# A change to a kernel

A Trainium2 kernel in raw Bass. Each change is traced through the code before it is run; then its result is given, and at the end why.

## The inputs

From the reference program:

~~~python
D_MODEL = 1024
BATCH = 1
SEQ = 512
DEPTH = 1
DEC_BATCH = 1
DEC_SEQ = 64
PAST_LEN = 256
CHUNK = 64
QBLOCK = 128
HEAD_DIM = 64
A_HEADS = 8
A_KV_HEADS = 2
IDX_HEADS = 8
IDX_DIM = 64
B_HEADS = 4
TOPK_MAX = 256
D_FF = -(-8 * D_MODEL // (3 * 256)) * 256
ROPE_THETA = 10000.0
EPS = 1e-6
A_WIDTH = A_HEADS * HEAD_DIM
A_KV_WIDTH = A_KV_HEADS * HEAD_DIM
IDX_Q_WIDTH = IDX_HEADS * IDX_DIM
B_QK_WIDTH = B_HEADS * 2 * HEAD_DIM
B_V_WIDTH = B_HEADS * 2 * HEAD_DIM
IN_SPLITS = (A_WIDTH, A_KV_WIDTH, A_KV_WIDTH, IDX_Q_WIDTH, IDX_DIM, IDX_HEADS,
             B_QK_WIDTH, B_QK_WIDTH, B_V_WIDTH, D_MODEL, D_MODEL)
IN_COLS = sum(IN_SPLITS)
SPLIT_POINTS = tuple(sum(IN_SPLITS[:i + 1]) for i in range(len(IN_SPLITS) - 1))
IDX_SCALE = (IDX_HEADS * IDX_DIM) ** -0.5
ATTN_SCALE = HEAD_DIM ** -0.5
kernel_name = 'hybrid_dsa_diff_stream_encoder_step'
_drawn_inputs = setup_inputs
def setup_inputs(seed: int = 0) -> dict:
    key = jax.random.key(seed)
    ks = jax.random.split(key, 32)
    D = D_MODEL
    def nrm(k, shape, scale):
        return jax.random.normal(k, shape, jnp.float32) * scale
    return {
        'x_prompt': nrm(ks[0], (BATCH, SEQ, D), 1.0),
        'x_sample': nrm(ks[1], (DEC_BATCH, DEC_SEQ, D), 1.0),
        'cache_a_k': nrm(ks[2], (DEPTH, DEC_BATCH, PAST_LEN, A_KV_HEADS, HEAD_DIM), 1.0),
        'cache_a_v': nrm(ks[3], (DEPTH, DEC_BATCH, PAST_LEN, A_KV_HEADS, HEAD_DIM), 1.0),
        'cache_idx_k': nrm(ks[4], (DEPTH, DEC_BATCH, PAST_LEN, IDX_DIM), 1.0),
        'cache_b_k': nrm(ks[5], (DEPTH, DEC_BATCH, PAST_LEN, B_HEADS, 2, HEAD_DIM), 1.0),
        'cache_b_v': nrm(ks[6], (DEPTH, DEC_BATCH, PAST_LEN, B_HEADS, 2 * HEAD_DIM), 1.0),
        'c_prompt': nrm(ks[7], (BATCH, D), 1.0),
        'c_sample': nrm(ks[8], (DEC_BATCH, D), 1.0),
        'w_ada': nrm(ks[9], (DEPTH, D, 6 * D), 0.5 * D ** -0.5),
        'b_ada': nrm(ks[10], (DEPTH, 6 * D), 0.02),
        'g_pre_mix': 1.0 + nrm(ks[11], (DEPTH, D), 0.05),
        'g_post_mix': 1.0 + nrm(ks[12], (DEPTH, D), 0.05),
        'g_pre_ffn': 1.0 + nrm(ks[13], (DEPTH, D), 0.05),
        'g_post_ffn': 1.0 + nrm(ks[14], (DEPTH, D), 0.05),
        'w_in': nrm(ks[15], (DEPTH, D, IN_COLS), D ** -0.5),
        'lam_q1': nrm(ks[16], (DEPTH, HEAD_DIM), 0.1),
        'lam_k1': nrm(ks[17], (DEPTH, HEAD_DIM), 0.1),
        'lam_q2': nrm(ks[18], (DEPTH, HEAD_DIM), 0.1),
        'lam_k2': nrm(ks[19], (DEPTH, HEAD_DIM), 0.1),
        'w_o_a': nrm(ks[20], (DEPTH, A_WIDTH, D), A_WIDTH ** -0.5),
        'w_o_b': nrm(ks[21], (DEPTH, B_V_WIDTH, D), B_V_WIDTH ** -0.5),
        'w_out': nrm(ks[22], (DEPTH, D, D), D ** -0.5),
        'w_gate': nrm(ks[23], (DEPTH, D, D_FF), D ** -0.5),
        'w_up': nrm(ks[24], (DEPTH, D, D_FF), D ** -0.5),
        'w_down': nrm(ks[25], (DEPTH, D_FF, D), D_FF ** -0.5),
    }
def setup_inputs(seed=0):
    import zlib
    import numpy as np
    out = dict(_drawn_inputs(seed))
    spreads = {}
    factors = {'g_post_mix': 3.707, 'g_pre_ffn': 2.902, 'g_post_ffn': 3.882}
    for name, (base, spread) in spreads.items():
        noise = np.random.default_rng([zlib.crc32(name.encode()), seed]).standard_normal(out[name].shape)
        drawn = base * np.exp(spread * noise) if base else spread * noise
        out[name] = __import__('jax').numpy.asarray(drawn.astype(out[name].dtype))
    for name, factor in factors.items():
        out[name] = (out[name] * factor).astype(out[name].dtype)
    return out
~~~

## The kernel

This version passes the check below. Parts that the changes do not touch are left out, as marked.

~~~python
import math
from contextlib import ExitStack
import numpy as np
import concourse.bass as bass
from concourse import mybir
F32 = mybir.dt.float32
F32R = mybir.dt.float32r
ALU = mybir.AluOpType
ACT = mybir.ActivationFunctionType
AX = mybir.AxisListType
P = 128
D = 1024
KC = D // P
NS, NP_ = 64, 512
T = NS + NP_
HALF = T // 2
PAST = 256
KEYS = PAST + T
HD = 64
FF = 2816
FC = FF // P
AW, AKV, IQ, IH = 512, 128, 512, 8
BW = 512
TOPK_P, TOPK_S = min(256, NP_ // 4), min(256, (PAST + NS) // 4)
VW = AKV + BW
VWI = VW + IH
# ... lines 27 to 37 left out
NKEY = [PAST + NS, P, 2 * P, 3 * P, 4 * P]
# ... lines 39 to 42 left out
ROUNDS = [TOPK_S // 8, 0] + [TOPK_P // 8] * 3
MBOFF = [sum(NKEY[:i]) for i in range(5)]
# ... lines 45 to 65 stand in the diff
    return ch
CH = plan()
C_OUT = len(CH)
C_GU = C_OUT + KC
C_DN = C_GU + 2 * FC
AT = {c: i for i, c in enumerate(CH)}
# ... lines 72 to 74 left out
KT_AT = {c: i for i, c in enumerate(KTILES)}
N_KI = ROPE_AT[("qi", 3)] + 1
# ... lines 77 to 87 stand in the diff
    for c, values in zip(ROPES[:N_KI], ((), (0, 1, 2), (3, 4, 5), (6, 7), ())):
        last = project(c, last, values)
    s += [("split", c) for c in last] + [("vload",)]
# ... lines 91 to 122 left out
    load = [sum(2.0 if CH[c] in KT_AT else 0.8 for c in split_in[u]) for u in range(20)]
# ... lines 124 to 129 left out
        cut = (len(fill[u]) + 1) // 2
# ... lines 131 to 145 left out
        for part, half in ((fill[u][:cut], 0), (fill[u][cut:], 1)):
# ... lines 147 to 163 left out
def build(nc, a, o):
    with ExitStack() as ctx:
# ... lines 166 to 179 left out
        cstat, _ = sb("cstat", [P, KC * 4 + P - 4], F32R)
        cs4 = cstat[:, 0:KC * 4].rearrange("p (k f) -> p k f", f=4)
        row, _ = sb("row", [P, 512])
        ident, _ = sb("ident", [P, P])
        ones, _ = sb("ones", [P, P])
        ada, _ = sb("ada", [P, 48, 2])
        bada, _ = sb("bada", [P, 48, 2])
        gains, _ = sb("gains", [P, 4, KC])
        gs, _ = sb("gs", [P, 2, KC, 2])
        gg, _ = sb("gg", [P, 2, KC, 2])
        ct, _ = sb("ct", [P, KC, 2])
        cf, _ = sb("cf", [P, KC, 2])
        hmask, _ = sb("hmask", [P, 2])
# ... lines 193 to 205 left out
        raw, _ = sb("raw", [P, RAW, 1024])
        rawd, _ = sb("rawd", [P, 2, BLK_DOWN * P], where=raw_off)
        off_whi = at["x"]
        whi, _ = sb("whi", [P, RING, 1024], F32R)
        off_wlo = at["x"]
        wlo, _ = sb("wlo", [P, RING, 1024], F32R)
# ... lines 212 to 216 left out
        hh, e1 = sb("hh", [P, KC, T], F32R)
        hl, _ = sb("hl", [P, KC, T], F32R)
# ... lines 219 to 226 left out
        ki, e = sb("ki", [P, 2, 2, KEYS], F32R, n)
# ... lines 228 to 251 left out
        raw0, n = sb("raw0", [P, RAW0, 1024], F32, A0)
        assert n <= e
        sq0, n = sb("sq0", [P, KC, T], F32, e)
        assert n <= v_off
        xt, n = sb("xt", [P, KC, T], F32, v_off)
        lamv, n = sb("lamv", [P, 4, HD], F32, n)
        acc0, n = sb("acc0", [P, T], F32, n)
        hf0, n = sb("hf0", [P, 3, T], F32, n)
        rstd0, n = sb("rstd0", [P, T], F32, n)
        rms0, n = sb("rms0", [P, T], F32, n)
# ... lines 262 to 272 left out
        rawa, n = sb("rawa", [P, RAW_A, 1024], F32, n)
        ahi, n = sb("ahi", [P, RING_A, 1024], F32R, n)
        alo, n = sb("alo", [P, RING_A, 1024], F32R, n)
# ... lines 276 to 298 left out
        lg = pb("lg", [P, 2, 512])
        tb = pb("tb", [P, 512])
        pvb = pb("pvb", [P, 512])
        def sem(name):
            return ctx.enter_context(nc.semaphore(name))
        c_in, misc_in, trig_in, vcache_in = sem("c_in"), sem("misc_in"), sem("trig_in"), sem("vcache_in")
        xres_in = sem("xres_in")
# ... lines 306 to 312 stand in the diff
        k_out = [sem(f"k_out{i}") for i in range(len(KTILES))]
        vp_out, vs_out = sem("vp_out"), sem("vs_out")
        y_out = sem("y_out")
        g_out = [sem(f"g_out{i}") for i in range(2)]
        g_in = [sem(f"g_in{i}") for i in range(2)]
# ... lines 318 to 324 stand in the diff
        down_used = sem("down_used")
        pj_full = sem("pj_full")
        pj_act = sem("pj_act")
        pj_dve = sem("pj_dve")
        consts = sem("consts")
        c_silu, c_hi, c_lo = sem("c_silu"), sem("c_hi"), sem("c_lo")
        ada_sb, ada_cols, ada_done = sem("ada_sb"), sem("ada_cols"), sem("ada_done")
        sq_ready, rstd_ready, xr_dve, xr_pool = sem("sq_ready"), sem("rstd_ready"), sem("xr_dve"), sem("xr_pool")
        hf_ready, h_hi, h_lo = sem("hf_ready"), sem("h_hi"), sem("h_lo")
        mod_ready, zs_ready, zc_ready = sem("mod_ready"), sem("zs_ready"), sem("zc_ready")
# ... lines 335 to 345 left out
        ysq_ready, acc_ready, acc_zero = sem("ysq_ready"), sem("acc_ready"), sem("acc_zero")
# ... lines 347 to 354 left out
        tile_of = {}
# ... lines 356 to 359 left out
        tile("A", "stat0")
        for s in SCHED:
            if s[0] == "end":
                tile("A", s[1])
            elif s[0] == "v":
                tile("A", ("v", s[1]))
# ... lines 366 to 382 left out
        def taken(n, who):
            return takers[:n + 1].count(who)
        def pj_free(pe, n):
            if n >= 2:
                who = takers[n - 2]
                pe.wait_ge(pj_act if who == "A" else pj_dve, taken(n - 2, who))
        SPANS = ((1, 0, NS), (0, NS, T))
        HALF_SPANS = (((1, 0, NS), (0, NS, HALF)), ((0, HALF, T),))
        def two(ap):
            return ap.rearrange("p (a b) -> p a b", a=2)
# ... lines 393 to 411 stand in the diff
                if k == 0:
                    eng.wait_ge(down_used, d + 1)
                    return
                tile = T_DN + d
            elif c >= C_GU:
# ... lines 417 to 425 stand in the diff
                tile = tile_of[c]
            eng.wait_ge(pj_full, full(tile) if turns is None else turns * chunks + full(tile))
        def slot_free(eng, c):
            if c >= RING:
                wait_used(eng, c - RING)
        def wait_x1(eng, n, kc):
            if kc in RES_POOL:
                eng.wait_ge(x1_pool, n * len(RES_POOL) + RES_POOL.index(kc) + 1)
# ... lines 434 to 448 left out
        def rope_dst_free(eng, c):
# ... lines 450 to 460 left out
            elif name == "qa":
                eng.wait_ge(qk_ready, 5 * (3 + j))
# ... lines 463 to 466 left out
            return ROPE_AT[("qb", g)] if g < 4 else ROPE_AT[("qa", g - 4)]
        block = ctx.enter_context(nc.Block())
# ... lines 469 to 480 stand in the diff
                    src = a["w_s"][S_OUT + c - C_OUT]
                else:
                    src = a["w_s"][W_ROW[name]]
                sp.dma_start(raw[:, raw_slot(c), :], src).then_inc(raw_in[raw_slot(c)], 16)
            def load_v(k):
                if k >= RAW_V:
                    sp.wait_ge(wv_lo, k - RAW_V + 1)
                sp.dma_start(rawv[:, k % RAW_V, :], a["w_v"][k]).then_inc(rawv_in[k % RAW_V], 16)
# ... lines 489 to 496 stand in the diff
                sp.dma_start(gates[d % 2][:, :, :], g_raw[d]).then_inc(g_in[d % 2], 16)
            def load_keys(k):
                r = ROPE_AT[k]
                if r >= 2:
                    sp.wait_ge(rope_hi, r - 1)
                    sp.wait_ge(rope_lo, r - 1)
                    if ROPES[r - 2] in KT_AT:
# ... lines 504 to 520 stand in the diff
                    load_keys(KTILES[0])
# ... lines 522 to 528 left out
                if i == 0:
# ... lines 530 to 535 left out
                    load_ada(0)
# ... lines 537 to 543 stand in the diff
                        load_gates(i + 1)
                if c - 2 > AT[KTILES[0]] and c - 2 < C_OUT and CH[c - 2] in KT_AT:
                    load_keys(CH[c - 2])
            wait_used(sp, AT[("gb", KC - 1)])
            sp.dma_start(xres[:, :, :], a["xT"]).then_inc(xres_in, 16)
# ... lines 549 to 574 left out
        def _(act):
            def hi(c):
                wait_raw(act, c)
                slot_free(act, c)
                act.activation(whi[:, slot(c), :], raw_of(c), ACT.Copy).then_inc(w_hi, 1)
# ... lines 580 to 583 left out
            act.activation(cf[:, :, :], ct[:, :, :], ACT.Silu).then_inc(c_silu, 1)
# ... lines 585 to 617 stand in the diff
                n, r = tile_of[c], ROPE_AT[CH[c]]
                act.wait_ge(pj_full, full(n))
                if r == 0:
                    act.wait_ge(h_lo, KC)
# ... lines 622 to 626 left out
            def rope_split(c):
# ... lines 628 to 631 left out
                if name in KT_AT:
# ... lines 633 to 635 left out
                    dst = kz_of(name)
# ... lines 637 to 659 left out
            for s in SCHED:
# ... lines 661 to 688 left out
                elif s[0] == "exp":
# ... lines 690 to 696 left out
                    for m in range(2):
                        src = lg[:, m, 0:NKEY[t]] if diff else ee[:, u % 3, m, 0:NKEY[t]]
                        ins = act.activation(ee[:, u % 3, m, 0:NKEY[t]], src, ACT.Exp, bias=nmx[:, u, m:m + 1],
                                             scale=-1.0, accum_out=esum[:, u, m:m + 1])
# ... lines 701 to 713 left out
                elif s[0] == "bnorm":
                    squares(19)
                    act.wait_ge(osq_ready, 20)
                    act.activation(orms[:, :], osq[:, :], ACT.Sqrt, bias=eps[:, 0:1], scale=1.0 / P)\
                       .then_inc(on_rms, 1)
            for out_sem in (vp_out, vs_out, *k_out):
                act.wait_ge(out_sem, 16)
# ... lines 721 to 731 stand in the diff
                    act.wait_ge(pj_dve, taken(tile_of[("otr", 3)], "D"))
# ... lines 733 to 754 left out
            def gained(n, d, h):
                for w, c0, c1 in HALF_SPANS[h]:
                    ins = act.activation(ymix[:, d, c0:c1], pj[n % 2][:, h, c0 - h * HALF:c1 - h * HALF], ACT.Copy,
                                         scale=gg[:, 1, d, w:w + 1])
# ... lines 759 to 764 left out
            def last_tile(n, d, h):
# ... lines 766 to 770 left out
                act.activation(rms3[:, h * HALF:(h + 1) * HALF], pj[tile_of["stat3"] % 2][:, h, 0:HALF], ACT.Sqrt,
                               bias=eps[:, 0:1], scale=1.0 / D).then_inc(rms3_ready, 1)
# ... lines 773 to 792 left out
            def gu(i, t0, n_tiles):
                for t in range(t0, t0 + n_tiles):
                    n = T_GU + 2 * t
                    act.wait_ge(pj_full, i * 6 + full(n))
                    if t:
                        act.wait_ge(pj_dve, i * 3 + taken(n - 1, "D"))
                    act.activation(two(sg[:, :]), pj_view(n), ACT.Silu).then_inc(pj_act, 1)
                    if t == FC - 1:
                        hi_down(0, 0)
# ... lines 802 to 808 stand in the diff
                    act.activation(fh[:, bass.ds(i * 3 + t, 1), :].rearrange("p a n -> p (a n)"),
# ... lines 810 to 824 left out
        def _(pool):
            pool.memset(cstat[:, :].bitcast(F32), 0.0).then_inc(consts, 1)
            pool.memset(ones[:, :], 1.0).then_inc(consts, 1)
            pool.memset(eps[:, :], EPS).then_inc(consts, 1)
            def lo(c):
                wait_raw(pool, c)
                pool.wait_ge(w_hi, c + 1)
# ... lines 832 to 860 stand in the diff
                    c = s[1]
                    if CH[c] not in ROPE_AT:
                        lo(c + RING)
                    else:
                        r = ROPE_AT[CH[c]]
                        pool.wait_ge(pj_act, taken(tile_of[c], "A"))
# ... lines 867 to 903 left out
            def residual():
                pool.wait_ge(y_scaled, KC)
                for i, kc in enumerate(RES_POOL):
                    pool.tensor_tensor(ymix[:, kc, :], ymix[:, kc, :], rstd1[:, :], ALU.mult).then_inc(yr_ready, 1)
                    pool.wait_ge(yr_ready, i + 1)
                    pool.tensor_tensor(x1[:, kc, :], ymix[:, kc, :], xres[:, kc, :], ALU.add).then_inc(x1_pool, 1)
            for d in range(KC):
                if d < KC - 1:
                    lo(C_OUT + d + RING)
                y_tile(d)
            lo(C_OUT + KC - 1 + RING)
# ... lines 915 to 927 stand in the diff
                    pool.tensor_tensor(xr1[:, own, :], x1[:, own, :], rstd2[:, :], ALU.mult).then_inc(xr_pool, 1)
            def gu_lo(i, t0, n_tiles):
                for t in range(t0, t0 + n_tiles):
# ... lines 931 to 937 stand in the diff
                                               whi[:, slot(c), :].bitcast(F32), ALU.subtract).then_inc(w_lo, 1)
# ... lines 939 to 942 left out
            pool.wait_ge(pj_full, full(tile_of["stat1"]))
# ... lines 944 to 958 left out
        def _(v):
# ... lines 960 to 964 left out
            v.wait_ge(consts, 3)
# ... lines 966 to 1013 stand in the diff
                                    ALU.subtract).then_inc(a_lo, 1)
            v.wait_ge(lam_exp, 1)
            link(v.tensor_tensor(lam[:, 2:3], lam[:, 0:1], lam[:, 1:2], ALU.subtract))
            link(v.tensor_scalar(lam[:, 2:3], lam[:, 2:3], -1.0, -LAM_INIT, ALU.mult, ALU.add))
# ... lines 1018 to 1020 left out
                v.wait_ge(pj_act, taken(tile_of[c], "A"))
                half_turn(v)
            def rope_lo_part(c):
# ... lines 1024 to 1026 left out
                if name in KT_AT:
                    dst = kz_of(name)
# ... lines 1029 to 1143 left out
            for i, kc in enumerate(OT_ORDER):
# ... lines 1145 to 1148 left out
                v.tensor_tensor(otl[:, kc, :], oT[:, kc, :], oth[:, kc, :].bitcast(F32), ALU.subtract).then_inc(ot_lo, 1)
                if kc in (5, 6, 7):
                    lo_ada(kc - 5)
            def gain_gate(n, gt):
                for w in range(2):
                    v.tensor_tensor(gg[:, n, :, w], ada[:, gt * KC:gt * KC + KC, w], gains[:, 2 * n + 1, :],
# ... lines 1155 to 1161 stand in the diff
                    gain_scale(1, 4 * KC)
                elif n == 11:
                    gain_gate(1, 5)
            for d in range(KC):
# ... lines 1166 to 1176 left out
                v.wait_ge(pj_dve, taken(n + 1, "D"))
# ... lines 1178 to 1180 left out
                v.tensor_tensor(mt[:, :], ga, gb, ALU.add).then_inc(m_ready, 1)
            for i in range(KC, 2 * KC):
                if i % 2 == 0:
# ... lines 1184 to 1190 stand in the diff
                    if i < len(RES_DVE):
                        kc = RES_DVE[i]
                        v.tensor_tensor(ymix[:, kc, :], ymix[:, kc, :], rstd1[:, :], ALU.mult).then_inc(dve, 1)
# ... lines 1194 to 1229 left out
            for h in range(2):
                c0, c1 = h * HALF, (h + 1) * HALF
# ... lines 1232 to 1237 left out
                for i in range(pairs + 1):
                    if i < pairs:
                        y2 = ymix[:, 2 * i:2 * i + 2, c0:c1]
                        v.tensor_tensor(y2, y2, r2, ALU.mult).then_inc(yr3_ready, 1)
                    if i:
                        y2, x2 = ymix[:, 2 * i - 2:2 * i, c0:c1], x1[:, 2 * i - 2:2 * i, c0:c1]
                        v.wait_ge(yr3_ready, pairs * h + i)
                        v.tensor_tensor(x2, y2, x2, ALU.add).then_inc(x2_ready, 1)
# ... lines 1246 to 1278 stand in the diff
            def stat(tile, blocks_, waits):
                pj_free(pe, tile)
                for i, x in enumerate(blocks_):
                    pe.wait_ge(*waits[i])
                    for h in range(2):
                        ins = mm(pj[tile % 2][:, h, 0:HALF], ones[:, :], x[:, h * HALF:(h + 1) * HALF], start=(i == 0),
                                 stop=(i == len(blocks_) - 1))
                ins.then_inc(pj_full, 1)
            def blocks(c, tile, kcs, xh, xl, first, last):
                for kc in kcs:
                    b = kc * P
                    for w, x in ((whi, xh), (whi, xl), (wlo, xh)):
                        for h in range(2):
                            ins = mm(pj[tile % 2][:, h, 0:HALF], w[:, slot(c), b:b + P], x[:, kc, h * HALF:(h + 1) * HALF],
# ... lines 1293 to 1307 stand in the diff
                if dst >= 4:
                    pe.wait_ge(on_ready, src + 1)
                else:
                    pe.wait_ge(o_ready, 20 + 5 * (src + 1))
                for t in range(5):
                    to = pj[tile % 2][:, 0, P * (t - 1):P * t] if t else pj[tile % 2][:, 1, 0:P]
                    ins = pe.transpose(to, ob[:, 5 * src + 4 - t, :], ident[:, :])
# ... lines 1315 to 1321 stand in the diff
                    if k0 == 0:
# ... lines 1323 to 1330 stand in the diff
                elif s[0] == "otr":
                    outputs(s[1], s[2])
                elif s[0] == "vload":
# ... lines 1334 to 1382 left out
                elif s[0] == "pv":
# ... lines 1384 to 1389 left out
                    for m in range(1 if diff else 2):
                        n = sets_before(u) + m
                        pe.wait_ge(pt_ready, n + 1)
                        col = AKV + P * g if diff else 0
# ... lines 1394 to 1399 left out
            for d in range(KC):
                if d and d % 2 == 0:
# ... lines 1402 to 1408 stand in the diff
                    pj_free(pe, tile)
                    if d == 0:
                        pe.wait_ge(ot_lo, KC // 2 * (i + 1))
                    kcs = range(KC // 2, KC) if name == "ob" else range(KC // 2)
                    blocks(c, tile, kcs, oth, otl, kcs[0], kcs[-1]).then_inc(pj_full, 1)
            for d in range(KC):
                if d % 2 == 0:
                    ada_rows(3 + KC // 2 + d // 2)
# ... lines 1417 to 1423 stand in the diff
                    if d == 0:
# ... lines 1425 to 1431 stand in the diff
                for q in range(2 * t0, 2 * (t0 + n_tiles)):
                    tile = T_GU + q
                    pe.wait_ge(w_lo, i * 6 + lo_count(C_GU + q))
                    if q >= 2:
                        who = takers[tile - 2]
                        pe.wait_ge(pj_act if who == "A" else pj_dve, i * 3 + taken(tile - 2, who))
# ... lines 1438 to 1500 left out
C_QA, C_KA, C_VA, C_QI = 0, AW, AW + AKV, AW + 2 * AKV
C_KI = C_QI + IQ
C_WI = C_KI + HD
C_QB = C_WI + IH
C_KB, C_VB = C_QB + BW, C_QB + 2 * BW
C_GA = C_VB + BW
C_GB = C_GA + D
IN_CHUNKS = ([(("ki", 0), pair(C_KI, C_KI))]
# ... lines 1509 to 1513 left out
W_ROW = {name: i for i, (name, _) in enumerate(IN_CHUNKS)}
S_WO = len(IN_CHUNKS)
W_ROW.update({("wo", d): S_WO + d for d in range(KC)})
S_OUT = S_WO + KC
def kernel(**inputs):
# ... lines 1519 to 1523 left out
    def chunk(w):
        return w.reshape(-1, P, w.shape[1]).transpose(1, 0, 2).reshape(P, -1)
    def columns(v):
        return v.reshape(-1, P).T
    w_in = x["w_in"][0]
    ws = [chunk(w_in[:, cols]) for _, cols in IN_CHUNKS]
# ... lines 1530 to 1532 left out
    ws += [chunk(x["w_out"][0][:, d * P:(d + 1) * P]) for d in range(KC)]
    for i in range(FC):
        ws += [chunk(x[n][0][:, i * P:(i + 1) * P]) for n in ("w_gate", "w_up")]
    v_cols = [*range(C_VA, C_VA + AKV), *range(C_VB, C_VB + BW), *range(C_WI, C_WI + IH)]
# ... lines 1537 to 1543 stand in the diff
    inv = (1.0 / (_np.float32(10000.0) ** (_np.arange(half, dtype=_np.float32) / _np.float32(half)))).astype(_np.float32)
    ang = (pos[None, :] * inv[:, None]).astype(_np.float32)
    cos, sin = _np.cos(ang).astype(_np.float32), _np.sin(ang).astype(_np.float32)
# ... lines 1547 to 1549 left out
    for name, j in KTILES:
        a_, b_ = ck[name] if name in ck else [x["cache_b_k"][0, 0, :, j, m] for m in range(2)]
        both = _np.concatenate([a_, b_], axis=1).T
# ... lines 1553 to 1559 stand in the diff
        "gains": _np.stack([columns(x[n][0]) for n in ("g_pre_mix", "g_post_mix", "g_pre_ffn", "g_post_ffn")], axis=1),
        "lamv": _np.broadcast_to(_np.stack([x[n][0] for n in ("lam_q1", "lam_q2", "lam_k1", "lam_k2")])[None], (P, 4, HD)),
        "hmask": _np.stack([own == 0, own == 1], axis=1).astype(_np.float32),
        "cos": _np.tile(cos, (4, 1)), "sin": _np.concatenate([-sin, -sin, sin, sin], axis=0),
# ... lines 1564 to 1581 left out
    for rows, v in ((slice(NS, T), vp), (slice(0, NS), vs)):
# ... lines 1583 to 1586 left out
    return tuple(_np.ascontiguousarray(t) for t in res)
~~~

## The check

Each version is built for the chip and then run in the instruction-level simulator with its race detector on. The run must end, and the outputs must be finite and agree with the reference within bounds. A version can fail by a data race, a semaphore race, a deadlock, NaN or inf, wrong values, a read of memory that it has not written, or a refusal by the build. The simulator fills memory that was never written with NaN and refuses most reads of bytes that still belong to an earlier tile.

## Change 1, to the kernel above

~~~diff
--- before.py
+++ after.py
@@ -45,21 +45,20 @@
 NG = 8
 NU = NG * 5
 RING, RAW, RAW0 = 3, 3, 7
-C_STAT0 = 5
 RING_A, RAW_A = 3, 2
 RAW_V = 7
-N_ADA, N_ADA0 = 48, 16
+N_BLK, N_ADA, ADA0 = 16, 32, 4
 GATES = [(name, d) for d in range(KC) for name in ("ga", "gb")]
 FILL_B = [("qb", 1), *GATES[0:2], ("kb", 2), ("qb", 2), *GATES[2:4], ("kb", 3), ("qb", 3), *GATES[4:7],
           ("ka", 0), ("qa", 0), *GATES[7:9]]
 FILL_A = [("qa", 1), GATES[9], ("qa", 2), GATES[10], ("qa", 3), *GATES[11:16]]
 OT_ORDER = (4, 5, 6, 7, 0, 1, 2, 3)
+N_FIRST = 2
 RES_POOL = (2, 5)
 RES_DVE = (0, 1, 3, 4, 6, 7)
 RES_ORDER = (0, 1, 3, 2, 4, 6, 5, 7)
 def plan():
-    ch = [("ada", n, q) for n in range(4) for q in range(4)]
-    ch += [("ki", 0)] + [("qi", j) for j in range(4)]
+    ch = [("ki", 0)] + [("qi", j) for j in range(4)]
     ch += [("kb", 0), ("qb", 0), ("kb", 1)]
     ch += FILL_B + FILL_A
     ch += [("wo", d) for d in range(KC)]
@@ -77,11 +76,11 @@
 def slot(c):
     return (c - C_DN + 1) % RING
 def raw_slot(c):
-    return (c - N_ADA0) % RAW
+    return c % RAW
 def schedule():
     s = []
     def project(c, waiting, values=()):
-        s.extend([("part", AT[c], 0, KC)] + [("split", w) for w in waiting] + [("end", AT[c])]
+        s.extend([("part", AT[c], 0, KC)] * (AT[c] >= N_FIRST) + [("split", w) for w in waiting] + [("end", AT[c])]
                  + [("vsplit", k) for k in values])
         return [AT[c]]
     last = []
@@ -306,7 +305,7 @@
         raw0_in = [sem(f"raw0_in{i}") for i in range(RAW0)]
         raw_in = [sem(f"raw_in{i}") for i in range(RAW)]
         rawa_in = [sem(f"rawa_in{i}") for i in range(RAW_A)]
-        x_in = sem("x_in")
+        x_in = [sem(f"x_in{i}") for i in range(2)]
         a_hi, a_lo = sem("a_hi"), sem("a_lo")
         down_in = [sem(f"down_in{i}") for i in range(2)]
         cache_in = [sem(f"cache_in{i}") for i in range(len(KTILES))]
@@ -318,7 +317,7 @@
         gate_ready = sem("gate_ready")
         w_hi = sem("w_hi")
         w_lo = sem("w_lo")
-        w_lo_dve = sem("w_lo_dve")
+        blk_full, blk_read, gs_ready, xn_ready = sem("blk_full"), sem("blk_read"), sem("gs_ready"), sem("xn_ready")
         wv_hi, wv_lo = sem("wv_hi"), sem("wv_lo")
         rawv_in = [sem(f"rawv_in{i}") for i in range(RAW_V)]
         ada_used = sem("ada_used")
@@ -393,19 +392,15 @@
         def pj_view(n):
             return pj[n % 2][:, :, 0:HALF]
         def lo_count(c):
-            return c + 1 - N_ADA0
+            return c + 1
         def wait_lo(eng, c):
-            if c < N_ADA0:
-                eng.wait_ge(w_lo_dve, c + 1)
-            else:
-                eng.wait_ge(w_lo, lo_count(c))
+            eng.wait_ge(w_lo, lo_count(c))
         def wait_raw(eng, c):
-            if c < N_ADA0:
-                eng.wait_ge(raw0_in[c % RAW0], 16 * (c // RAW0 + 1))
-            else:
-                eng.wait_ge(raw_in[raw_slot(c)], 16 * ((c - N_ADA0) // RAW + 1))
+            eng.wait_ge(raw_in[raw_slot(c)], 16 * (c // RAW + 1))
         def raw_of(c):
-            return raw0[:, c % RAW0, :] if c < N_ADA0 else raw[:, raw_slot(c), :]
+            return raw[:, raw_slot(c), :]
+        def ada_bank(b):
+            return (lg[:, 0, 0:2], lg[:, 1, 0:2], tb[:, 0:2], pvb[:, 0:2])[b % 4]
         def wait_used(eng, c, turns=None, chunks=0):
             if c >= C_DN:
                 d, k = divmod(c - C_DN, 2)
@@ -417,9 +412,6 @@
                 tile = T_GU + c - C_GU
             elif c >= C_OUT:
                 tile = T_OUT + c - C_OUT
-            elif CH[c][0] == "ada":
-                eng.wait_ge(ada_used, c + 1)
-                return
             elif CH[c][0] == "wo":
                 tile = tile_of[("oa", CH[c][1])]
             else:
@@ -469,12 +461,7 @@
         @block.sync
         def _(sp):
             def load(c):
-                if c < N_ADA0:
-                    if c >= RAW0:
-                        sp.wait_ge(w_lo_dve, c - RAW0 + 1)
-                    sp.dma_start(raw_of(c), a["w_ada"][c]).then_inc(raw0_in[c % RAW0], 16)
-                    return
-                if c >= N_ADA0 + RAW:
+                if c >= RAW:
                     wait_lo(sp, c - RAW)
                 name = CH[c] if c < C_OUT else None
                 if name is None:
@@ -489,8 +476,8 @@
             def load_ada(k):
                 if k >= RAW_A:
                     sp.wait_ge(a_lo, k - RAW_A + 1)
-                if k < N_ADA - N_ADA0:
-                    sp.dma_start(rawa[:, k % RAW_A, :], a["w_ada"][N_ADA0 + k]).then_inc(rawa_in[k % RAW_A], 16)
+                if k < N_ADA:
+                    sp.dma_start(rawa[:, k % RAW_A, :], a["w_ada"][k]).then_inc(rawa_in[k % RAW_A], 16)
             def load_gates(d):
                 if d >= 2:
                     sp.wait_ge(m_ready, d - 1)
@@ -504,17 +491,21 @@
                         sp.wait_ge(k_out[KT_AT[ROPES[r - 2]]], 16)
                 sp.dma_start(ro[:, r % 2, 0:PAST], a["cache_k"][KT_AT[k]]).then_inc(cache_in[KT_AT[k]], 16)
             sp.dma_start(ct[:, :, :], a["cT"]).then_inc(c_in, 16)
-            for h in range(2):
-                sp.dma_start(xt[:, 4 * h:4 * h + 4, :], a["xT"][:, 4 * h:4 * h + 4, :]).then_inc(x_in, 16)
-            for c in range(N_ADA0 + 3):
-                load(c)
-                if c == 1:
-                    for dst, src in ((ident, "ident"), (bada, "bada"), (gains, "gains"), (lamv, "lamv"),
-                                     (hmask, "hmask")):
-                        sp.dma_start(dst[...], a[src]).then_inc(misc_in, 16)
+            for dst, src in ((bada, "bada"), (gains, "gains"), (ident, "ident"), (lamv, "lamv"), (hmask, "hmask")):
+                sp.dma_start(dst[...], a[src]).then_inc(misc_in, 16)
+            for b in range(N_BLK):
+                if b >= RAW0:
+                    sp.wait_ge(blk_full, b - RAW0 + 1)
+                sp.dma_start(raw0[:, b % RAW0, :], a["w_blk"][b]).then_inc(raw0_in[b % RAW0], 16)
+                if b == 3:
+                    for h in range(2):
+                        sp.dma_start(xt[:, 4 * h:4 * h + 4, :], a["xT"][:, 4 * h:4 * h + 4, :]).then_inc(x_in[h], 16)
+                if b in (7, 9):
+                    load((b - 7) // 2)
             sp.dma_start(cos[:, :], a["cos"]).then_inc(trig_in, 16)
             sp.dma_start(sin[:, :], a["sin"]).then_inc(trig_in, 16)
-            for c in range(N_ADA0 + 3, C_OUT + 10):
+            load(2)
+            for c in range(RAW, C_OUT + 10):
                 load(c)
                 if c == AT[("qi", 3)] - 1:
                     sp.wait_ge(h_lo, KC)
@@ -537,7 +528,7 @@
                     load_ada(1)
                     load_gates(1)
                 if i >= 0:
-                    if 2 * i + 2 < N_ADA - N_ADA0:
+                    if 2 * i + 2 < N_ADA:
                         load_ada(2 * i + 2)
                         load_ada(2 * i + 3)
                     if 1 <= i < KC - 1:
@@ -585,33 +576,34 @@
             act.wait_ge(consts, 3)
             act.wait_ge(c_silu, 1)
             act.activation(cs4[:, :, 0:2], cf[:, :, :], ACT.Copy).then_inc(c_hi, 1)
-            act.wait_ge(x_in, 32)
             for kc in range(KC):
+                if kc % 4 == 0:
+                    act.wait_ge(x_in[kc // 4], 16)
                 act.activation(sq0[:, kc, :], xt[:, kc, :], ACT.Square).then_inc(sq_ready, 1)
-            for c in range(RING):
-                hi(c)
             def rows(n):
-                act.wait_ge(ada_used, 4 * (n + 1))
-                if n:
-                    act.wait_ge(ada_cols, n)
+                act.wait_ge(ada_used, 4 * (n - ADA0 + 1))
+                if n > ADA0:
+                    act.wait_ge(ada_cols, n - ADA0)
                 act.activation(row[0:4, :], lg[0:4, n % 2, :], ACT.Copy).then_inc(ada_sb, 1)
             def rms(tile, dst, n):
                 act.wait_ge(pj_full, full(tile))
                 act.wait_ge(consts, 3)
                 act.activation(two(dst[:, :]), pj_view(tile), ACT.Sqrt, bias=eps[:, 0:1], scale=1.0 / D)\
                    .then_inc(pj_act, 1)
-            for c in range(N_ADA0 - 2):
-                hi(c + RING)
-                if c % 4 == 3:
-                    rows(c // 4)
-                if c == C_STAT0 - 1:
-                    rms(tile_of["stat0"], rms0, 0)
-            rows(N_ADA0 // 4 - 1)
+            rms(tile_of["stat0"], rms0, 0)
             for kc in range(KC):
+                act.wait_ge(gs_ready, kc + 1)
+                act.wait_ge(xn_ready, kc + 1)
+                if kc >= 3:
+                    act.wait_ge(h_lo, kc - 2)
+                for w, c0, c1 in SPANS:
+                    ins = act.activation(hf0[:, kc % 3, c0:c1], xt[:, kc, c0:c1], ACT.Identity,
+                                         bias=ada[:, kc, w:w + 1], scale=gs[:, 0, kc, w:w + 1])
+                ins.then_inc(hf_ready, 1)
                 act.wait_ge(hf_ready, kc + 1)
                 act.activation(hh[:, kc, :], hf0[:, kc % 3, :], ACT.Copy).then_inc(h_hi, 1)
-                if kc in (1, 3):
-                    hi(N_ADA0 + 1 + kc // 2)
+                if kc in (0, 1, 3):
+                    hi(kc - kc // 2)
             act.wait_ge(lam_dots, 1)
             act.activation(lam[:, 0:2], lam[:, 0:2], ACT.Exp).then_inc(lam_exp, 1)
             def rope_evac(c):
@@ -721,11 +713,11 @@
             for out_sem in g_out:
                 act.wait_ge(out_sem, 16 * KC)
             def hi_ada(k):
-                if k >= N_ADA - N_ADA0:
+                if k >= N_ADA:
                     return
                 act.wait_ge(rawa_in[k % RAW_A], 16 * (k // RAW_A + 1))
                 if k >= RING_A:
-                    act.wait_ge(ada_used, N_ADA0 + k - RING_A + 1)
+                    act.wait_ge(ada_used, k - RING_A + 1)
                 act.activation(ahi[:, k % RING_A, :], rawa[:, k % RAW_A, :], ACT.Copy).then_inc(a_hi, 1)
             for kc in OT_ORDER:
                 if kc == 3:
@@ -802,7 +794,7 @@
                     for k in range(2):
                         c = C_GU + 2 * t + k + RING
                         if c < C_DN:
-                            act.wait_ge(raw_in[raw_slot(c)], i * 32 + 16 * ((c - N_ADA0) // RAW + 1))
+                            act.wait_ge(raw_in[raw_slot(c)], i * 32 + 16 * (c // RAW + 1))
                             wait_used(act, c - RING, i, 6)
                             act.activation(whi[:, slot(c), :], raw[:, raw_slot(c), :], ACT.Copy).then_inc(w_hi, 1)
                     act.wait_ge(pj_dve, i * 3 + taken(n + 1, "D"))
@@ -832,29 +824,13 @@
                 slot_free(pool, c)
                 pool.tensor_tensor(wlo[:, slot(c), :], raw_of(c), whi[:, slot(c), :].bitcast(F32), ALU.subtract)\
                     .then_inc(w_lo, 1)
-            pool.wait_ge(sq_ready, 2)
-            pool.tensor_tensor(acc0[:, :], sq0[:, 0, :], sq0[:, 1, :], ALU.add).then_inc(acc_ready, 1)
-            for kc in range(2, KC):
-                pool.wait_ge(sq_ready, kc + 1)
-                pool.wait_ge(acc_ready, kc - 1)
-                pool.tensor_tensor(acc0[:, :], acc0[:, :], sq0[:, kc, :], ALU.add).then_inc(acc_ready, 1)
-            pool.wait_ge(rstd_ready, 1)
-            for kc in range(KC):
-                pool.tensor_tensor(xt[:, kc, :], xt[:, kc, :], rstd0[:, :], ALU.mult).then_inc(xr_pool, 1)
-            lo(N_ADA0)
-            pool.wait_ge(mod_ready, 2)
             def modulate(n, sh, xr, hf, kc):
                 for w, c0, c1 in SPANS:
                     ins = pool.tensor_scalar(hf[:, c0:c1], xr[:, c0:c1], gs[:, n, kc, w:w + 1], ada[:, sh + kc, w:w + 1],
                                              ALU.mult, ALU.add)
                 ins.then_inc(hf_ready, 1)
-            for kc in range(KC):
-                pool.wait_ge(xr_pool, kc + 1)
-                if kc >= 3:
-                    pool.wait_ge(h_lo, kc - 2)
-                modulate(0, 0, xt[:, kc, :], hf0[:, kc % 3, :], kc)
-            lo(N_ADA0 + 1)
-            lo(N_ADA0 + 2)
+            for c in range(RING):
+                lo(c)
             pool.wait_ge(trig_in, 32)
             for s in SCHED:
                 if s[0] == "end":
@@ -915,13 +891,13 @@
             pool.wait_ge(xres_in, 16)
             pool.wait_ge(rstd_ready, 2)
             residual()
-            pool.wait_ge(mod_ready, 4)
+            pool.wait_ge(mod_ready, 2)
             pool.wait_ge(rstd_ready, 3)
             for kc in range(KC):
                 if kc in RES_DVE:
                     pool.wait_ge(xr_dve, RES_DVE.index(kc) + 1)
                 else:
-                    pool.wait_ge(xr_pool, KC + RES_POOL.index(kc) + 1)
+                    pool.wait_ge(xr_pool, RES_POOL.index(kc) + 1)
                 modulate(1, 3 * KC, xr1[:, kc, :], hf1[:, kc, :], kc)
                 if kc in (0, 3):
                     own = RES_POOL[kc // 3]
@@ -931,7 +907,7 @@
                     for k in range(2):
                         c = C_GU + 2 * t + k + RING
                         if c < C_DN:
-                            pool.wait_ge(raw_in[raw_slot(c)], i * 32 + 16 * ((c - N_ADA0) // RAW + 1))
+                            pool.wait_ge(raw_in[raw_slot(c)], i * 32 + 16 * (c // RAW + 1))
                             pool.wait_ge(w_hi, i * 6 + (c + 1))
                             wait_used(pool, c - RING, i, 6)
                             pool.tensor_tensor(wlo[:, slot(c), :], raw[:, raw_slot(c), :],
@@ -966,48 +942,61 @@
             v.wait_ge(c_hi, 1)
             v.tensor_tensor(cs4[:, :, 2:4], cf[:, :, :], cs4[:, :, 0:2].bitcast(F32), ALU.subtract).then_inc(c_lo, 1)
             def ada_columns(n):
-                v.wait_ge(ada_cols, n + 1)
+                v.wait_ge(ada_cols, n - ADA0 + 1)
                 link(v.tensor_copy(t4[:, :, :], tb[:, 0:16].rearrange("p (a b) -> p a b", a=4)))
                 dst = ada[:, 4 * n:4 * n + 4, :]
                 link(v.tensor_tensor(dst, t4[:, :, 0:2], t4[:, :, 2:4], ALU.add))
                 v.tensor_tensor(dst, dst, bada[:, 4 * n:4 * n + 4, :], ALU.add).then_inc(ada_done, 1)
-            def lo(c):
-                wait_raw(v, c)
-                v.wait_ge(w_hi, c + 1)
-                v.tensor_tensor(wlo[:, slot(c), :], raw_of(c), whi[:, slot(c), :].bitcast(F32), ALU.subtract)\
-                 .then_inc(w_lo_dve, 1)
-            for c in range(RING):
-                lo(c)
             v.wait_ge(misc_in, 16 * 5)
             link(v.tensor_tensor(lamv[:, 0:2, :], lamv[:, 0:2, :], lamv[:, 2:4, :], ALU.mult))
             v.tensor_reduce(lam[:, 0:2], lamv[:, 0:2, :], AX.X, ALU.add).then_inc(lam_dots, 1)
-            for c in range(N_ADA0):
-                if c + RING < N_ADA0:
-                    lo(c + RING)
-                if c % 4 == 1 and c > 4:
-                    ada_columns(c // 4 - 1)
-                if c == C_STAT0 - 1:
-                    v.wait_ge(pj_act, taken(tile_of["stat0"], "A"))
-                    v.reciprocal(rstd0[:, :], rms0[:, :]).then_inc(rstd_ready, 1)
-            ada_columns(3)
-            v.wait_ge(ada_done, 4)
+            def take_block(b):
+                kc, shift = divmod(b, 2)
+                col = kc if shift else KC + kc
+                v.wait_ge(blk_full, b + 1)
+                v.tensor_tensor(ada[:, col, :], ada_bank(b), bada[:, col, :], ALU.add).then_inc(blk_read, 1)
+                if shift:
+                    v.wait_ge(blk_read, b)
+                    v.tensor_scalar(gs[:, 0, kc, :], ada[:, KC + kc, :], 1.0, gains[:, 0, kc:kc + 1], ALU.add, ALU.mult)\
+                     .then_inc(gs_ready, 1)
+            def normalise(kc):
+                v.tensor_tensor(xt[:, kc, :], xt[:, kc, :], rstd0[:, :], ALU.mult).then_inc(xn_ready, 1)
+            for b in range(4):
+                take_block(b)
+            v.wait_ge(sq_ready, 2)
+            v.tensor_tensor(acc0[:, :], sq0[:, 0, :], sq0[:, 1, :], ALU.add).then_inc(acc_ready, 1)
+            for kc in range(2, KC):
+                v.wait_ge(sq_ready, kc + 1)
+                v.wait_ge(acc_ready, kc - 1)
+                v.tensor_tensor(acc0[:, :], acc0[:, :], sq0[:, kc, :], ALU.add).then_inc(acc_ready, 1)
+            v.wait_ge(pj_act, taken(tile_of["stat0"], "A"))
+            v.reciprocal(rstd0[:, :], rms0[:, :]).then_inc(rstd_ready, 1)
+            v.wait_ge(rstd_ready, 1)
+            normalise(0)
+            normalise(1)
+            for b in range(4, 8):
+                take_block(b)
             def gain_scale(n, sc):
                 for w in range(2):
                     v.scalar_tensor_tensor(out=gs[:, n, :, w], in0=ada[:, sc:sc + KC, w], scalar=1.0,
                                            in1=gains[:, 2 * n, :], op0=ALU.add, op1=ALU.mult).then_inc(mod_ready, 1)
-            gain_scale(0, KC)
             def modulated_lo(n, hf, hi_, lo_, kc):
                 v.wait_ge(h_hi, n * KC + kc + 1)
                 v.tensor_tensor(lo_[:, kc, :], hf, hi_[:, kc, :].bitcast(F32), ALU.subtract).then_inc(h_lo, 1)
             for kc in range(KC):
+                if kc + 2 < KC:
+                    normalise(kc + 2)
                 modulated_lo(0, hf0[:, kc % 3, :], hh, hl, kc)
+                if 2 * kc + 8 < N_BLK:
+                    take_block(2 * kc + 8)
+                    take_block(2 * kc + 9)
             def v_lo(k):
                 v.wait_ge(rawv_in[k % RAW_V], 16 * (k // RAW_V + 1))
                 v.wait_ge(wv_hi, k + 1)
                 v.tensor_tensor(wv_l[:, k, :], rawv[:, k % RAW_V, :], wv_h[:, k, :].bitcast(F32), ALU.subtract)\
                  .then_inc(wv_lo, 1)
             def lo_ada(k):
-                if k < N_ADA - N_ADA0:
+                if k < N_ADA:
                     v.wait_ge(rawa_in[k % RAW_A], 16 * (k // RAW_A + 1))
                     v.wait_ge(a_hi, k + 1)
                     v.tensor_tensor(alo[:, k % RING_A, :], rawa[:, k % RAW_A, :], ahi[:, k % RING_A, :].bitcast(F32),
@@ -1155,7 +1144,7 @@
                                     ALU.mult).then_inc(gg_ready, 1)
             def ada_ends(n):
                 ada_columns(n)
-                v.wait_ge(ada_done, n + 1)
+                v.wait_ge(ada_done, n - ADA0 + 1)
                 if n == 5:
                     gain_gate(0, 2)
                 elif n == 9:
@@ -1184,7 +1173,7 @@
                     ada_ends(3 + i // 2)
                 lo_ada(2 * i + RING_A)
                 lo_ada(2 * i + RING_A + 1)
-            ada_ends(N_ADA // 4 - 1)
+            ada_ends(ADA0 + N_ADA // 4 - 1)
             def residual():
                 v.wait_ge(y_scaled, KC)
                 for i in range(len(RES_DVE) + 1):
@@ -1246,33 +1235,34 @@
         @block.tensor
         def _(pe):
             mm = pe.matmul
-            pe.wait_ge(consts, 2)
-            pe.wait_ge(c_lo, 1)
-            def ada_chunk(c):
-                n, q = divmod(c, 4)
-                if c < N_ADA0:
-                    wait_lo(pe, c)
-                    ws = (whi, wlo)
-                    s = slot(c)
-                else:
-                    pe.wait_ge(a_lo, c - N_ADA0 + 1)
-                    ws = (ahi, alo)
-                    s = (c - N_ADA0) % RING_A
-                if q == 0 and n == N_ADA0 // 4:
+            def ada_block(b):
+                pe.wait_ge(raw0_in[b % RAW0], 16 * (b // RAW0 + 1))
+                if b >= 4:
+                    pe.wait_ge(blk_read, b - 3)
+                for kc in range(KC):
+                    ins = mm(ada_bank(b), raw0[:, b % RAW0, kc * P:(kc + 1) * P], cf[:, kc, :], start=(kc == 0),
+                             stop=(kc == KC - 1))
+                ins.then_inc(blk_full, 1)
+            def ada_chunk(k):
+                n, q = ADA0 + k // 4, k % 4
+                pe.wait_ge(a_lo, k + 1)
+                ws = (ahi, alo)
+                s = (k) % RING_A
+                if k == 0:
                     pe.wait_ge(e_ready, NU)
                     pe.wait_ge(pt_ready, sets)
-                if q == 0 and n >= 2:
-                    pe.wait_ge(ada_sb, n - 1)
-                for k in range(2):
-                    kc = 2 * q + k
+                if q == 0 and n >= ADA0 + 2:
+                    pe.wait_ge(ada_sb, n - ADA0 - 1)
+                for j in range(2):
+                    kc = 2 * q + j
                     for part, w in enumerate(ws):
-                        ins = mm(lg[:, n % 2, :], cstat[:, 4 * kc:4 * kc + P], w[:, s, k * 512:(k + 1) * 512],
+                        ins = mm(lg[:, n % 2, :], cstat[:, 4 * kc:4 * kc + P], w[:, s, j * 512:(j + 1) * 512],
                                  start=(kc == 0 and part == 0), stop=(kc == KC - 1 and part == 1))
                 ins.then_inc(ada_used, 1)
             def ada_rows(n):
-                pe.wait_ge(ada_sb, n + 1)
-                if n:
-                    pe.wait_ge(ada_done, n)
+                pe.wait_ge(ada_sb, n - ADA0 + 1)
+                if n > ADA0:
+                    pe.wait_ge(ada_done, n - ADA0)
                 for k in range(4):
                     ins = pe.transpose(tb[:, 4 * k:4 * k + 4], row[0:4, k * P:(k + 1) * P], ident[0:4, 0:4])
                 ins.then_inc(ada_cols, 1)
@@ -1293,15 +1283,26 @@
                                      start=(kc == first and w is whi and x is xh),
                                      stop=(kc == last and w is wlo))
                 return ins
-            for c in range(N_ADA0):
-                ada_chunk(c)
-                if c == 3:
-                    pe.wait_ge(misc_in, 16 * 5)
-                if c == C_STAT0:
-                    stat(tile_of["stat0"], [acc0], [(acc_ready, KC - 1)])
-                if c % 4 == 0 and c:
-                    ada_rows(c // 4 - 1)
-            ada_rows(N_ADA0 // 4 - 1)
+            pe.wait_ge(consts, 2)
+            pe.wait_ge(c_silu, 1)
+            for b in range(4):
+                ada_block(b)
+            stat(tile_of["stat0"], [acc0], [(acc_ready, KC - 1)])
+            for b in range(4, N_BLK - KC):
+                ada_block(b)
+            for c in range(N_FIRST):
+                pj_free(pe, tile_of[c])
+            for kc in range(KC):
+                ada_block(N_BLK - KC + kc)
+                pe.wait_ge(h_lo, kc + 1)
+                for c in range(N_FIRST):
+                    if kc == 0:
+                        wait_lo(pe, c)
+                    ins = blocks(c, tile_of[c], [kc], hh, hl, 0, KC - 1)
+                    if kc == KC - 1:
+                        ins.then_inc(pj_full, 1)
+            pe.wait_ge(misc_in, 16 * 5)
+            pe.wait_ge(c_lo, 1)
             def outputs(src, dst):
                 tile = tile_of[("otr", dst)]
                 pj_free(pe, tile)
@@ -1315,7 +1316,6 @@
                 ins.then_inc(pj_full, 1)
             ix = 0
             sets = 0
-            pe.wait_ge(h_lo, 1)
             for s in SCHED:
                 if s[0] == "part":
                     c, k0, k1 = s[1], s[2], s[3]
@@ -1323,8 +1323,6 @@
                         wait_lo(pe, c)
                         pj_free(pe, tile_of[c])
                     for kc in range(k0, k1):
-                        if c == N_ADA0:
-                            pe.wait_ge(h_lo, kc + 1)
                         ins = blocks(c, tile_of[c], [kc], hh, hl, 0, KC - 1)
                         if kc == KC - 1:
                             ins.then_inc(pj_full, 1)
@@ -1402,7 +1400,7 @@
                     ada_rows(3 + d // 2)
                 c = AT[("wo", d)]
                 for i, name in enumerate(("ob", "oa")):
-                    ada_chunk(N_ADA0 + 2 * d + i)
+                    ada_chunk(2 * d + i)
                     if i == 0:
                         wait_lo(pe, c)
                     tile = tile_of[(name, d)]
@@ -1417,7 +1415,7 @@
                 tile = T_OUT + d
                 for kc in range(KC):
                     if kc % (KC // 2) == 0:
-                        ada_chunk(N_ADA0 + 2 * KC + 2 * d + 2 * kc // KC)
+                        ada_chunk(2 * KC + 2 * d + 2 * kc // KC)
                     if kc == 0:
                         wait_lo(pe, C_OUT + d)
                         pj_free(pe, tile)
@@ -1425,7 +1423,7 @@
                         pe.wait_ge(m_lo, kc + 1)
                     ins = blocks(C_OUT + d, tile, [kc], mh, ml, 0, KC - 1)
                 ins.then_inc(pj_full, 1)
-            ada_rows(N_ADA // 4 - 1)
+            ada_rows(ADA0 + N_ADA // 4 - 1)
             stat(tile_of["stat1"], [acc1, sq1[:, KC - 1, :]], [(acc_ready, 2 * (KC - 1)), (ysq_ready, KC)])
             stat(tile_of["stat2"], [sq1[:, kc, :] for kc in RES_ORDER], [(sq_ready, KC + i + 1) for i in range(KC)])
             def gu(i, t0, n_tiles):
@@ -1537,7 +1535,8 @@
     w_d = _np.stack([chunk(x["w_down"][0][k * BLK_DOWN * P:(k + 1) * BLK_DOWN * P, d * P:(d + 1) * P])
                      for d in range(KC) for k in range(2)])
     w_ada = _np.stack([chunk(x["w_ada"][0][q * 256:(q + 1) * 256, n * 512:(n + 1) * 512])
-                       for n in range(12) for q in range(4)])
+                       for n in range(ADA0, 12) for q in range(4)])
+    w_blk = _np.stack([chunk(x["w_ada"][0][:, i * P:(i + 1) * P]) for kc in range(KC) for i in (KC + kc, kc)])
     tokens = _np.concatenate([x["x_sample"][0], x["x_prompt"][0]], axis=0)
     pos = _np.concatenate([PAST + _np.arange(NS), _np.arange(NP_)]).astype(_np.float32)
     half = HD // 2
@@ -1553,7 +1552,7 @@
         caches.append(both[pair(0, HD)])
     cv = _np.concatenate([x["cache_a_v"][0, 0].reshape(PAST, AKV), x["cache_b_v"][0, 0].reshape(PAST, BW)], axis=1)
     arrays = {
-        "w_s": _np.stack(ws), "w_v": w_in[:, v_cols].reshape(KC, P, VWI), "w_ada": w_ada, "w_d": w_d,
+        "w_s": _np.stack(ws), "w_v": w_in[:, v_cols].reshape(KC, P, VWI), "w_ada": w_ada, "w_blk": w_blk, "w_d": w_d,
         "xT": tokens.T.reshape(KC, P, T).transpose(1, 0, 2),
         "cT": _np.stack([columns(x["c_prompt"][0]), columns(x["c_sample"][0])], axis=2),
         "bada": _np.stack([columns(x["b_ada"][0])] * 2, axis=2),
~~~

### Trace

1. The hunks, in the diff's order.
   - Constants and `plan`: the 16 "ada" chunks leave `CH`; `N_BLK, N_ADA, ADA0 = 16, 32, 4` and `N_FIRST = 2` appear.
   - `raw_slot`, `project`: slot becomes `c % RAW`; the first two chunks lose their "part" entry.
   - Semaphores: `x_in` becomes two; `w_lo_dve` goes; `blk_full`, `blk_read`, `gs_ready`, `xn_ready` come.
   - Helpers: `lo_count`, `wait_lo`, `wait_raw`, `raw_of` lose the ada branch; `ada_bank` names `lg` 0, `lg` 1, `tb`, `pvb`.
   - `wait_used`: the ada branch goes.
   - SP: 16 block loads into `raw0`, with `xt`, `load(0)` and `load(1)` between them.
   - ACT: two waits for x, `rows` recounted, modulation moved here from Pool, `hi(0..2)` between the trips.
   - Pool: square sums, normalising and the first modulation leave; `lo(0..2)` come; `mod_ready` and `xr_pool` recounted.
   - DVE: `take_block`, `normalise`, the square sums, and a new `modulated_lo` loop.
   - PE: `ada_block`, recounted `ada_chunk` and `ada_rows`, and the first two projections inside a loop over `kc`.
   - Host: `w_ada` starts at row group 4; `w_blk` is added.

2. Host layout. `w_blk` runs `for kc in range(KC) for i in (KC + kc, kc)`, so block 0 is column block 8, block 1 is 0, block 2 is 9, and block 3 is 1. `take_block` has `kc, shift = divmod(b, 2)` and `col = kc if shift else KC + kc`, which gives 8, 0, 9, 1. These agree. Each block is `[P, 1024]`, which is one `raw0` slot.

3. `raw0` reuse. SP at `b >= 7` waits `blk_full >= b - 6`, so block 7 waits for block 0 to be consumed, and block 15 waits for 9. PE waits `raw0_in[b % 7] >= 16 * (b // 7 + 1)`. Each slot has only one DMA in flight because the reload follows the matmul's own increment. The slot reuse is ordered.

4. PSUM banks. Block 4 reuses `lg[:, 0]` and PE waits `blk_read >= 1`; block 11 reuses bank 3 and waits `blk_read >= 8`, the read of block 7. `start=(kc == 0)` begins each group afresh, and a bank holds only one open group. The operands `raw0` and `cf` are both F32 in SBUF, and the output is in PSUM, which TensorE may write.

5. Does the statistic stall? PE issues blocks 0 to 3, then `stat` waits `acc_ready >= 7`. DVE takes blocks 0 to 3 (`blk_full` 1 to 4), then forms seven sums after `sq_ready` 2 to 8. ACT raises `sq_ready` 8 times before it waits on stat0. DVE then computes `rstd0`, raises `xn_ready` to 2, and takes blocks 4 to 7, which PE issues after stat0. After this `blk_full` = 8, `blk_read` = 8, `gs_ready` = 4.

6. Do ACT, Pool and SP let the first loop trip go? ACT at `kc` 0 needs `gs_ready` 1 and `xn_ready` 1, both present, and then does `hi(0)`. At `kc` 1 it needs 2 and 2, and then does `hi(1)`. `if kc in (0, 1, 3): hi(kc - kc // 2)` gives 0, 1, 2. Pool runs `lo(0)`, `lo(1)` behind them. `load(0)` follows block 7's load and `load(1)` follows block 9's, which needs `blk_full` 3. So PE's `wait_lo(pe, 0)` and `wait_lo(pe, 1)` at `kc` 0 are satisfied without DVE's later work.

7. Does the interleave of blocks with projections match on both engines? The PE loop body is
   `ada_block(N_BLK - KC + kc)` followed by `pe.wait_ge(h_lo, kc + 1)`.
   With `N_BLK - KC = 8`, PE's order is:
   - kc 0: block 8 (`blk_full` 9), wait `h_lo >= 1`
   - kc 1: block 9 (10), wait `h_lo >= 2`
   - kc 2: block 10 (11), wait `h_lo >= 3`
   - kc 3: block 11 (12), wait `h_lo >= 4`
   PE produces one block per trip.

8. The DVE loop body is `normalise(kc + 2)`, `modulated_lo(0, ...)`, then, under `if 2 * kc + 8 < N_BLK`, `take_block(2 * kc + 8)` and `take_block(2 * kc + 9)`. DVE consumes two per trip:
   - kc 0: `h_lo` becomes 1; take 8 waits `blk_full >= 9`; take 9 waits `blk_full >= 10`
   - kc 1: `h_lo` becomes 2; take 10 waits `blk_full >= 11`; take 11 waits `blk_full >= 12`
   - kc 2: only here does `h_lo` become 3

9. Trip 0 runs: PE gets `h_lo` 1, finishes its matmuls, issues block 9, and DVE's take 9 passes. Trip 1 brings `h_lo` 2, so PE goes on to block 10. That block needs `blk_read >= 7`, and 10 are present, so `blk_full` reaches 11 and take 10 passes.
   PE now stands at `pe.wait_ge(h_lo, 3)`. DVE stands in `take_block(11)` at `v.wait_ge(blk_full, b + 1)`, which is 12.

10. Can anything else supply either count? `blk_full` is raised only by `ins.then_inc(blk_full, 1)` in `ada_block`, and block 11 is later in PE's own stream. At this stage `h_lo` is raised only by `modulated_lo` in DVE's stream, whose third call comes after `take_block(11)`. A look at the block count: 4 before stat0, 4 in `range(4, N_BLK - KC)`, and 3 in trips 0 to 2 make 11, one short of 12. Both engines wait in program order, since a wait sits in the engine's single instruction stream. The cycle does not depend on timing.

11. What do the others do? ACT at `kc` 2 needs `gs_ready` 3 and `xn_ready` 3, both present. At `kc` 3 it needs `gs_ready` 4, `xn_ready` 4 and `h_lo` 1. It reaches `kc` 5 and stops at `h_lo >= 3`. Pool goes on toward work that needs PE. None of them can break the cycle.

12. Is there a race before this point? ACT reads `ada[:, kc, ...]` after `gs_ready >= kc + 1`. For an odd block, `gs_ready` is attached to the scale instruction, while the add that writes the shift column stands one earlier on DVE and is not waited for by `v.wait_ge(blk_read, b)`, which covers only the block before. The Trainium skill's ScalarE/VectorE account calls the queue strict FIFO, and its VectorE page says the next op does not start until the pipe empties, yet warns that this is no data-visibility fence for a same-engine read. Here the read is cross-engine, behind the later instruction's completion, so a fault is, if at all, possible only in a strict detector. `hf0` reuse at `kc >= 3` is closed by `act.wait_ge(h_lo, kc - 2)`. `xt` normalising waits on `rstd_ready`.

13. The recounts elsewhere. ACT's `rows(4)` waits `ada_used >= 4`, and PE's `ada_rows(4)` waits `ada_sb >= 1`. Pool's `mod_ready` becomes 2 because only `gain_scale(1, ...)` remains. These agree, but the run would not reach them.

14. Weighing. The cycle of steps 7 to 10 is certain on every schedule: PE needs the third `h_lo` before issuing block 11, and DVE needs block 11 before producing the third `h_lo`. The shift-column ordering of step 12 is only a possibility. The forecast is a deadlock early in the kernel, between PE and DVE.

Verdict before the run: it deadlocks (chance of passing: 3 in 100).

### Result

The version deadlocked.

~~~text
DeadlockException: Deadlock detected!
simulate(): machine quiescent with 42 timeline(s) still parked — deadlock:
  core 0 I-190: parked on SemWait { wait: SyncWait { sync_type: semaphore, id: 176, ant_name: Some("h_lo"), wait_mode: sem_ge_imm, wait_value: Some(8), wait_reg: None }, receive_overhead_ns: 0 }
  core 0 I-1973: parked on SemWait { wait: SyncWait { sync_type: semaphore, id: 161, ant_name: Some("pj_act"), wait_mode: sem_ge_imm, wait_value: Some(2), wait_reg: None }, receive_overhead_ns: 35 }
  core 0 I-2677: parked on SemWait { wait: SyncWait { sync_type: semaphore, id: 145, ant_name: Some("blk_full"), wait_mode: sem_ge_imm, wait_value: Some(12), wait_reg: None }, receive_overhead_ns: 7 }
[cut]
~~~

## Trying a fix

Steps 7 to 10 found this fault: the printed `blk_full` wait of 12 is `take_block(11)`, ahead of DVE's third `h_lo`, while PE has issued only 11 blocks. A repair must issue blocks on PE in the pairs DVE takes; one take per trip would strand block 15 behind `modulated_lo` of `kc` 7.

~~~diff
--- before.py
+++ after.py
@@ -1294,5 +1294,6 @@
                 pj_free(pe, tile_of[c])
             for kc in range(KC):
-                ada_block(N_BLK - KC + kc)
+                for b in range(N_BLK - KC + 2 * kc, min(N_BLK - KC + 2 * kc + 2, N_BLK)):
+                    ada_block(b)
                 pe.wait_ge(h_lo, kc + 1)
                 for c in range(N_FIRST):
~~~

PE now issues blocks 8 and 9, then 10 and 11, before the third `h_lo` wait, so `take_block(11)` passes. Blocks 12 to 15 need `blk_read` 9 to 12, which DVE's trips 0 and 1 supply, and the `raw0` reloads need at most `blk_full` 9. Later trips have empty ranges. What remains is the shift-column ordering of step 12 and counts in left-out lines; in-order completion on DVE makes the first unlikely to fail. Chance of passing: 83 in 100.

The patched version passed the check.

The run confirms that PE and DVE now get through the loop; the patched version was not run on a chip. The patch cures the fault, but trips 4 to 7 lose their ada blocks, so less is interleaved with the projections.

The try's "must issue blocks on PE in the pairs" is too strong: block 15 is stranded only while the take follows `modulated_lo`. DVE's take loop could be mended instead.

## Why change 1 failed

Each engine's stream runs in order, so two engines deadlock when each waits for a count that the other raises only behind its own wait. Here PE's twelfth `blk_full` lies behind its wait for the third `h_lo`, and DVE's third `h_lo` lies behind its wait for the twelfth `blk_full`. Before the change PE ran all its first ada chunks ahead of the projections, and DVE finished `ada_columns(3)` before its first `modulated_lo`. A chip would hang too: the Trainium skill's page "Debugging Trainium Hangs" names an unsatisfiable set of semaphore waits as a usual cause.

The trace in hindsight. The forecast was right, and steps 7 to 10 decided it.

Step 11 is false in "It reaches `kc` 5 and stops at `h_lo >= 3`". `normalise(kc + 2)` has run for trips 0 and 1 only, so `xn_ready` is 4. ACT at `kc` 4 needs 5, and stops there. The conclusion that ACT cannot break the cycle stands. Step 3's "block 15 waits for 9" holds only as a count: `blk_full` 9 means that block 8, the earlier user of the slot, is consumed.

Step 1's "row group 4" is a group of 512 columns: `n` picks columns of `w_ada`, and `q` picks its rows.

Step 12's shift-column ordering is the same in the patched version, whose `take_block` is unchanged. Its simulator pass shows that the race detector does not object; for the chip it settles nothing. So the step's "possible only in a strict detector" and the try's "in-order completion on DVE" are not borne out for the chip by this run. Step 13's recounts were not reached in the failing run.

To carry over. When a change interleaves two in-order engines through two semaphores, tabulate for each trip what each engine has produced before its next wait. If one loop consumes more items per trip than the other hands over before that other is released again, find the trip where the lead runs out.
